# A change to a kernel

A Trainium2 kernel in Tile. Each change is traced through the code before it is run; then its result is given, and at the end why.

## The inputs

From the reference program:

~~~python
D_MODEL = 1024
BATCH = 1
SEQ = 4096
DEPTH = 1
CHUNK = 64
Q_BLOCK = 128
FOX_HEADS = 8
FOX_HEAD_DIM = 64
FOX_WIDTH = FOX_HEADS * FOX_HEAD_DIM
RET_HEADS = 4
RET_HEAD_DIM = 128
RET_WIDTH = RET_HEADS * RET_HEAD_DIM
D_MIX = FOX_WIDTH + RET_WIDTH
SPLIT_SIZES = [FOX_WIDTH, FOX_WIDTH, FOX_WIDTH, FOX_WIDTH, FOX_HEADS, RET_WIDTH, RET_WIDTH, RET_WIDTH, RET_WIDTH]
D_IN = sum(SPLIT_SIZES)
ROPE_BASE = 10000.0
NORM_EPS = 1e-6
GN_EPS = 1e-5
kernel_name = "hybrid_fox_retention_block"
_drawn_inputs = setup_inputs
def setup_inputs(seed: int = 0) -> dict:
    key = jax.random.key(seed)
    kx, kg1, kin, kfb, kout, kg2 = jax.random.split(key, 6)
    x = jax.random.normal(kx, (BATCH, SEQ, D_MODEL), jnp.float32)
    pre_norm_gain = 1.0 + 0.02 * jax.random.normal(kg1, (DEPTH, D_MODEL), jnp.float32)
    w_in = jax.random.normal(kin, (DEPTH, D_MODEL, D_IN), jnp.float32) * (D_MODEL ** -0.5)
    fox_forget_bias = jnp.linspace(1.0, 6.0, FOX_HEADS, dtype=jnp.float32)[None, :] + 0.01 * jax.random.normal(kfb, (DEPTH, FOX_HEADS), jnp.float32)
    w_out = jax.random.normal(kout, (DEPTH, D_MIX, D_MODEL), jnp.float32) * (D_MIX ** -0.5)
    post_norm_gain = 1.0 + 0.02 * jax.random.normal(kg2, (DEPTH, D_MODEL), jnp.float32)
    return {"x": x, "pre_norm_gain": pre_norm_gain, "w_in": w_in, "fox_forget_bias": fox_forget_bias, "w_out": w_out, "post_norm_gain": post_norm_gain}
def setup_inputs(seed=0):
    import zlib
    import numpy as np
    out = dict(_drawn_inputs(seed))
    spreads = {}
    factors = {}
    for name, (base, spread) in spreads.items():
        noise = np.random.default_rng([zlib.crc32(name.encode()), seed]).standard_normal(out[name].shape)
        drawn = base * np.exp(spread * noise) if base else spread * noise
        out[name] = __import__('jax').numpy.asarray(drawn.astype(out[name].dtype))
    for name, factor in factors.items():
        out[name] = (out[name] * factor).astype(out[name].dtype)
    return out
~~~

## The kernel

This version passes the check below. Parts that the changes do not touch are left out, as marked.

~~~python
import math
from contextlib import ExitStack
import concourse.bass as bass
import concourse.tile as tile
from concourse import mybir
from concourse._compat import with_exitstack
F32 = mybir.dt.float32
F32R = mybir.dt.float32r
F16 = mybir.dt.float16
BF16 = mybir.dt.bfloat16
AF = mybir.ActivationFunctionType
ALU = mybir.AluOpType
AX = mybir.AxisListType
D = 1024
KT = 8
FH = 8
RH = 4
NEG = -1.0e30
NORM_EPS = 1e-6
GN_EPS = 1e-5
PSHIFT = 24.0
PASSES = ((0, 0), (0, 1), (1, 0))
COST_MM = 216.0
PLO_POOL = (1,)
# ... lines 25 to 38 left out
):
    nc = tc.nc
    S = x.shape[1]
    NT = S // 128
    NB = S // 512
    x2 = x[0]
    w2 = w_in[0]
    wo2 = w_out[0]
    out2 = out[0]
    KC = max(8, NB + 1)
    BUFS = dict(w=8, xt=8, kc=KC, vt=KC, s4=5, xq=4, lq=2, s2=9, z1=5, pf=2, ph=5, pl=5, sm=13, cc=2, st=2, mx=2, pv=2, gen=2)
    sbp = ctx.enter_context(tc.tile_pool(name="sbp", bufs=1))
    psp = ctx.enter_context(tc.tile_pool(name="psp", bufs=1, space=bass.MemoryType.PSUM))
    drp = ctx.enter_context(tc.tile_pool(name="drp", bufs=1, space=bass.MemoryType.DRAM))
    cnt = [0]
    def SB(tag, shape, dt=F32):
        cnt[0] += 1
        return sbp.tile(shape, dt, tag=tag, name=f"{tag}_{cnt[0]}", bufs=BUFS.get(tag, 1))
    def PS(tag):
        cnt[0] += 1
        return psp.tile([128, 512], F32, tag=tag, name=f"{tag}_{cnt[0]}", bufs=BUFS[tag])
    def DR(name, shape, dt=F32):
        return drp.tile(shape, dt, tag=name, name=name)
    def f32(ap):
        return ap.bitcast(F32)
    def mm(o, lhsT, rhs, start, stop):
        nc.tensor.matmul(out=o, lhsT=lhsT, rhs=rhs, start=start, stop=stop, skip_group_check=True)
    def dma(o, i):
        nc.sync.dma_start(out=o, in_=i)
    chains = []
    def spawn(gen):
        if next(gen, None) is not None:
            chains.append(gen)
    def tick():
        for c in list(chains):
            if next(c, None) is None:
                chains.remove(c)
    def flush():
        while chains:
            tick()
    def tt(o, a, b, op):
        nc.vector.tensor_tensor(out=o, in0=a, in1=b, op=op)
    def ts(o, a, s1, s2, op0, op1):
        nc.vector.tensor_scalar(out=o, in0=a, scalar1=s1, scalar2=s2, op0=op0, op1=op1)
    def stt(o, a, s, b, op0, op1):
        nc.vector.scalar_tensor_tensor(out=o, in0=a, scalar=s, in1=b, op0=op0, op1=op1)
    XT = DR("XT", [NB, KT, 128, 2, 512])
    QL = [DR(f"QL{h}", [2, 64, S]) for h in range(FH)]
    KL = [DR(f"KL{h}", [2, 64, S]) for h in range(FH)]
    CK = DR("CK", [3, FH, S])
    ZO = DR("ZO", [3, 512])
    VD = [DR(f"VD{g}", [4, 128, NT, 129], F16) for g in range(2)]
    ZD = [DR(f"ZD{g}", [4, 128, NT, 64]) for g in range(2)]
    MX = [DR(f"MX{b}", [KT, 128, 4, 128]) for b in range(NB)]
# ... lines 93 to 106 left out
    vsc = [SB(f"vsc{g}", [128, 2]) for g in range(2)]
    state = [SB(f"state{h}", [128, 5, 128]) for h in range(2)]
    def setup():
        dma(gain, pre_gain[0].rearrange("(k p) -> p k", p=128))
        dma(csb, cst[:, 0:NC1])
    def setup2():
        dma(fbb, fbias[0:1, :].to_broadcast([128, FH]))
        nc.vector.memset(nhalf, -0.5)
        nc.vector.memset(onesr, 1.0)
        mk = SB("s2", [128, 2, 128])
        dma(mk, cst[:, NC1 : NC1 + 256].rearrange("p (a i) -> p a i", a=2))
        zo = SB("s2", [3, 512])
        nc.vector.memset(zo, 1.0)
        nc.vector.memset(zo[0:1], 0.0)
        dma(ZO, zo)
        on = SB("s2", [FH, 512])
        nc.vector.memset(on, 1.0)
        for b in range(NB):
            dma(CK[0, :, b * 512 : (b + 1) * 512], on)
        nc.vector.tensor_copy(out=idb, in_=idf)
        nc.vector.tensor_copy(out=maskT, in_=mk[:, 0, :])
        nc.vector.tensor_copy(out=maskM, in_=mk[:, 1, :])
    def w_raw(g, k):
        rows = slice(k * 128, (k + 1) * 128)
        raw = SB("s4", [128, 1024 + (FH if g == 0 else 0)])
        if g == 4:
            dma(raw, wo2[rows, :])
            return raw
        base = 0 if g < 2 else 2048 + FH
        src = w2[rows, base : base + 2048].rearrange("p (s c) -> p s c", s=4)[:, :, (g % 2) * 256 : (g % 2) * 256 + 256]
        if g == 0:
            dma(raw[:, 0:768].rearrange("p (s c) -> p s c", s=3), src[:, 0:3])
            dma(raw[:, 768:776], w2[rows, 2048 : 2048 + FH])
            dma(raw[:, 776:1032], src[:, 3])
        else:
            dma(raw.rearrange("p (s c) -> p s c", s=4), src)
        return raw
    def w_split(g, k, raw):
        wt = SB("w", [128, 2, 1024 + FH], F32R)
        n = raw.shape[1]
        hi, lo = wt[:, 0, 0:n], wt[:, 1, 0:n]
        if g == 4:
            nc.scalar.copy(out=hi, in_=raw)
            tt(lo, raw, f32(hi), ALU.subtract)
        else:
            gk = gain[:, k : k + 1]
            nc.scalar.activation(out=hi, in_=raw, func=AF.Copy, scale=gk)
            stt(lo, raw, gk, f32(hi), ALU.mult, ALU.subtract)
        return wt
    def v_scale(g, W):
        mk = SB("sm", [128, KT])
        for k in range(KT):
            nc.vector.tensor_reduce(out=mk[:, k : k + 1], in_=f32(W[k][:, 0, 512:768]), axis=AX.X, op=ALU.max, apply_absolute_value=True)
            if k + 1 < KT:
                yield 1
        m1 = SB("sm", [128, 1])
        nc.vector.tensor_reduce(out=m1, in_=mk, axis=AX.X, op=ALU.max)
        yield 1
        p = PS("gen")
        nc.tensor.transpose(p[0:1, 0:128], m1, idf)
        m2 = SB("sm", [1, 1])
        nc.vector.tensor_reduce(out=m2, in_=p[0:1, 0:128], axis=AX.X, op=ALU.max)
        yield 1
        ts(m2, m2, 1e-30, 1.0 / 32.0, ALU.max, ALU.mult)
        yield 1
        p2 = PS("gen")
        mm(p2[:, 0:1], onesr, m2, True, True)
        yield 1
        nc.vector.tensor_copy(out=vsc[g][:, 1:2], in_=p2[:, 0:1])
        nc.vector.reciprocal(out=vsc[g][:, 0:1], in_=p2[:, 0:1])
        yield 1
        ts(vsc[g][:, 0:1], vsc[g][:, 0:1], 0.5, None, ALU.mult, ALU.bypass)
    def a_load(b, n0, n1, tag="s4"):
        xs = []
        for t in range(n0, n1):
            xt_ = SB(tag, [128, D])
            dma(xt_, x2[b * 512 + t * 128 : b * 512 + (t + 1) * 128, :])
            xs.append(xt_)
        return xs
    def ptt(o, a, b, op):
        nc.gpsimd.tensor_tensor(out=o, in0=a, in1=b, op=op)
    def rstd_of(ss, n, scale, eps):
        v, r, a = (SB("sm", [128, 4])[:, 0:n] for _ in range(3))
        nc.gpsimd.tensor_scalar(out=v, in0=ss[:, 0:n], scalar1=scale, scalar2=eps, op0=ALU.mult, op1=ALU.add)
        ptt(r, v, nhalf[:, 0:n], ALU.pow)
        ptt(a, r, r, ALU.mult)
        ptt(a, a, v, ALU.mult)
        nc.gpsimd.tensor_scalar(out=a, in0=a, scalar1=-0.5, scalar2=1.5, op0=ALU.mult, op1=ALU.add)
        ptt(r, r, a, ALU.mult)
        return r
    def a_norm(xs):
        n = len(xs)
        ss = SB("sm", [128, 4])
        for t in range(n):
            junk = SB("s2", [128, D], BF16)
            nc.scalar.activation(out=junk, in_=xs[t], func=AF.Square, accum_out=ss[:, t : t + 1])
            yield 1
        r = rstd_of(ss, n, 1.0 / D, NORM_EPS)
        yield 1
        yield 1
        for t in range(n):
            ts(xs[t], xs[t], r[:, t : t + 1], None, ALU.mult, ALU.bypass)
            yield 1
    def split_bank(p, o):
        nc.scalar.copy(out=o[:, 0, :], in_=p)
        tt(o[:, 1, :], p, f32(o[:, 0, :]), ALU.subtract)
    def a_k(b, xs, t0, k, X):
        if t0 == 0:
            X.append(SB("kc" if b % 2 == 0 else "xt", [128, 2, 512], F32R))
        o = X[k]
        n = len(xs)
        p = PS("gen")
        for t in range(n):
            nc.tensor.transpose(p[:, t * 128 : (t + 1) * 128], xs[t][:, k * 128 : (k + 1) * 128], idf)
        sl = slice(t0 * 128, (t0 + n) * 128)
        nc.scalar.copy(out=o[:, 0, sl], in_=p[:, 0 : n * 128])
        yield 1
        tt(o[:, 1, sl], p[:, 0 : n * 128], f32(o[:, 0, sl]), ALU.subtract)
        if t0 + n == 4:
            for _ in range(3):
                yield 1
            dma(XT[b, k], f32(o))
    def xt_load(b, k):
        o = SB("xt", [128, 2, 512], F32R)
        dma(f32(o), XT[b, k])
        return o
    def unit(outs, lhs, rhss):
        for k in range(KT):
            for i, (pw, px) in enumerate(PASSES):
                for o, r in zip(outs, rhss):
                    mm(o, lhs(k, pw, px), r(k, pw, px), k == 0 and i == 0, k == KT - 1 and i == 2)
            yield k
    def unit_T(W, X, col, p):
        return unit([p], lambda k, pw, px: W[k][:, pw, col : col + 128], [lambda k, pw, px: X[k][:, px, :]])
    def unit_N(W, X, t, cols, ps):
        return unit(
            ps,
            lambda k, pw, px: X[k][:, px, t * 128 : (t + 1) * 128],
            [lambda k, pw, px, c=c: W[k][:, pw, c[0] : c[1]] for c in cols],
        )
    def evac_qk(p, g, b, j):
# ... lines 248 to 254 left out
        yield 1
        tt(lo, p, f32(hi), ALU.subtract)
        for _ in range(3):
            yield 1
        dst = QL if j < 2 else KL
        sl = slice(b * 512, (b + 1) * 512)
        for a in range(2):
            h = 4 * g + 2 * (j % 2) + a
            ps = slice(a * 64, (a + 1) * 64)
            if g == 0:
                dma(dst[h][ih, :, sl], f32(hi[ps]))
                dma(dst[h][1 - ih, :, sl], f32(lo[ps]))
            else:
                dma(dst[h][:, :, sl].rearrange("w p t -> p w t"), f32(st[ps]))
    def fox_stage():
        vst = SB("s4", [128, 4, 4, 129], F16)
        nc.gpsimd.memset(vst[:, :, :, 64:65], 1.0)
        return vst, [None]
    def evac_vz(pv_, pz, g, b, t, vst, zst, pf_=None, ff=None):
        if t % 2 == 0:
            zst[0] = SB("s2", [128, 4, 2, 64])
        zs = zst[0]
        f = vsc[g][:, 0:1]
        pvh = pv_.rearrange("p (h d) -> p h d", h=4)
        nc.scalar.activation(out=vst[:, :, t, 0:64], in_=pvh, func=AF.Copy, scale=f)
        th = SB("z1", [128, 256])
        nc.scalar.activation(out=th, in_=pz, func=AF.Tanh, scale=0.5)
        if pf_ is not None:
            tt(ff[:, t, :], pf_, fbb, ALU.add)
        yield 1
        stt(vst[:, :, t, 65:129], pvh, f, vst[:, :, t, 0:64], ALU.mult, ALU.subtract)
        stt(zs[:, :, t % 2, :], th.rearrange("p (h d) -> p h d", h=4), 1.0, pz.rearrange("p (h d) -> p h d", h=4), ALU.add, ALU.mult)
        for _ in range(3):
            yield 1
        if t % 2:
            dma(ZD[g][:, :, 4 * b + t - 1 : 4 * b + t + 1, :].rearrange("h p t d -> p h (t d)"), zs.rearrange("p h t d -> p h (t d)"))
        if t == 3:
            dma(VD[g][:, :, 4 * b : 4 * b + 4, :].rearrange("h p t d -> p h (t d)"), vst.rearrange("p h t d -> p h (t d)"))
    def forget_block(b, ff):
        n = 4 * FH
        f = ff.rearrange("p t h -> p (t h)")
        a = SB("sm", [128, n])
        e = SB("sm", [128, n])
        y = SB("sm", [128, n])
        q = SB("sm", [128, n])
        y2 = SB("sm", [128, n])
        yield 1
        yield 1
        stt(a, f, -1.0, f, ALU.mult, ALU.min)
        yield 1
        nc.scalar.activation(out=e, in_=a, func=AF.Exp)
        yield 1
        ts(y, e, 2.0, None, ALU.add, ALU.bypass)
        yield 1
        nc.vector.reciprocal(out=y, in_=y)
        yield 1
        tt(y, y, e, ALU.mult)
        yield 1
        tt(y2, y, y, ALU.mult)
        yield 1
        ts(q, y2, 1.0 / 17.0, None, ALU.mult, ALU.bypass)
        for c in (15.0, 13.0, 11.0, 9.0, 7.0, 5.0, 3.0):
            yield 1
            stt(q, q, 1.0 / c, y2, ALU.add, ALU.mult)
        yield 1
        stt(q, q, 1.0, y, ALU.add, ALU.mult)
        ts(a, f, 0.0, None, ALU.min, ALU.bypass)
        yield 1
        lf = SB("sm", [128, 4, FH])
        stt(lf.rearrange("p t h -> p (t h)"), q, -2.0, a, ALU.mult, ALU.add)
        yield 1
        yield 1
        p = PS("gen")
        for t in range(4):
            mm(p[0:FH, t * 128 : (t + 1) * 128], lf[:, t, :], tri, t == 0, t == 3)
        yield 1
        c = SB("s2", [FH, 512])
        carry = carries[-1]
        for t in range(4):
            sl = slice(t * 128, (t + 1) * 128)
            if t == 0 and carry is None:
                nc.vector.tensor_copy(out=c[:, sl], in_=p[0:FH, sl])
            else:
                prev = carry[:, 511:512] if t == 0 else c[:, t * 128 - 1 : t * 128]
                ts(c[:, sl], p[0:FH, sl], prev, None, ALU.add, ALU.bypass)
            yield 1
        carries.append(c)
        hi, lo = SB("xq", [FH, 512], F32R), SB("lq", [FH, 512], F32R)
        nc.scalar.activation(out=hi, in_=c, func=AF.Copy, scale=-8.0)
        yield 1
        stt(lo, c, -8.0, f32(hi), ALU.mult, ALU.subtract)
        for _ in range(3):
            yield 1
        dma(CK[1, :, b * 512 : (b + 1) * 512], f32(hi))
        dma(CK[2, :, b * 512 : (b + 1) * 512], f32(lo))
    carries = [None]
    def phase_f0():
        setup()
        xs = a_load(0, 0, 4, "xt")
        raws = [w_raw(0, 0), w_raw(0, 1)]
        setup2()
        spawn(a_norm(xs))
        flush()
        W = []
        X = []
        banks = [PS("st"), PS("st"), PS("mx"), PS("mx")]
        units = []
        vs = v_scale(0, W)
        for k in range(KT):
            W.append(w_split(0, k, raws[k]))
            if k + 2 < KT:
                raws.append(w_raw(0, k + 2))
            spawn(a_k(0, xs, 0, k, X))
            tick()
            if k == 0:
                units = [unit_T(W, X, j * 128, banks[j]) for j in range(4)]
            for u in units:
                next(u)
            next(vs)
        chains.append(vs)
        for j in range(4):
            spawn(evac_qk(banks[j], 0, 0, j))
            tick()
        for b in range(NB):
            more = b + 1 < NB
            nX = []
            todo = []
            if more:
                xa = a_load(b + 1, 0, 2)
                xb = a_load(b + 1, 2, 4)
                todo = [(xa, 0, k) for k in range(KT)] + [(xb, 2, k) for k in range(KT)]
            ff = SB("sm", [128, 4, FH])
            ticks = [0 if b else 16]
            def f0_tick():
                ticks[0] += 1
                n = ticks[0]
                tick()
                if more:
                    if n == 9 or (b == 0 and n == 17):
                        spawn(a_norm(xa))
                    if n == 18:
                        spawn(a_norm(xb))
                    if n >= 28 and (n % 2 == 0 or b == 0) and todo:
                        xs, t0, k = todo.pop(0)
                        spawn(a_k(b + 1, xs, t0, k, nX))
            if b:
                for j in range(4):
                    p = PS("st")
                    for k in unit_T(W, X, j * 128, p):
                        f0_tick()
                    spawn(evac_qk(p, 0, b, j))
            vst, zst = fox_stage()
            if not more:
                flush()
                attn_prologue()
            for t in range(4):
                pa = PS("mx")
                pb = PS("pv")
                last = not more and t == 3
                for k in unit_N(W, X, t, ((512, 776), (776, 1032)), [pa[:, 0:264], pb[:, 0:256]]):
                    f0_tick()
                    if last:
                        f1.pre(k)
                spawn(evac_vz(pa[:, 0:256], pb[:, 0:256], 0, b, t, vst, zst, pa[:, 256:264], ff))
            assert not todo
            spawn(forget_block(b, ff))
            X = nX
        flush()
    class Group:
        def __init__(self, g):
            self.g = g
            self.W, self.X, self.raws = [], [], []
            self.done = 0
        def pre(self, k):
            self.raws.append(w_raw(self.g, k))
            if k >= 1:
                self.W.append(w_split(self.g, k - 1, self.raws[k - 1]))
            if self.g < 4:
                self.X.append(xt_load(0, k))
        def finish_pre(self):
            for k in (KT - 1,):
                self.W.append(w_split(self.g, k, self.raws[k]))
    f1, r0, r1, og = Group(1), Group(2), Group(3), Group(4)
    nxt_group = {1: r0, 2: r1, 3: og}
    def group_blocks(G):
        X = G.X
        for b in range(NB):
            nX = []
            def hook(k, b=b, nX=nX):
                if b + 1 < NB:
                    nX.append(xt_load(b + 1, k))
                else:
                    nxt_group[G.g].pre(k)
            yield b, X, hook
            G.done = b + 1
            X = nX
    def fill_f1():
        G = f1
        G.finish_pre()
        W = G.W
        yield 10000.0
        spawn(v_scale(1, W))
        for b, X, hook in group_blocks(G):
            for j in range(4):
                p = PS("gen")
                for k in unit_T(W, X, j * 128, p):
                    yield 3 * COST_MM
                spawn(evac_qk(p, 1, b, j))
            vst, zst = fox_stage()
            for t in range(4):
                p = PS("gen")
                for k in unit_N(W, X, t, ((512, 1024),), [p]):
                    if t == 3:
                        hook(k)
                    yield 3 * COST_MM
                spawn(evac_vz(p[:, 0:256], p[:, 256:512], 1, b, t, vst, zst))
    def rope_evac(p, rp, o):
        t2 = SB("s2", [128, 512])
        tt(o, p, rp[:, 0, :], ALU.mult)
        yield 1
        tt(t2[0:64], p[64:128], rp[0:64, 1, :], ALU.mult)
        yield 1
        tt(t2[64:128], p[0:64], rp[64:128, 1, :], ALU.mult)
        yield 1
        tt(o, o, t2, ALU.add)
    def group_norm(o, b, h, zz):
        o3 = o.rearrange("p (c i) -> p c i", c=4)
        mv = SB("sm", [128, 4, 2])
        bs = SB("sm", [128, 4, 6])
        yield 1
        for c in range(4):
            nc.vector.bn_stats(out=bs[:, c, :], in_=o3[:, c, :])
            if c % 2:
                yield 1
        for c in range(4):
            nc.vector.bn_aggr(out=mv[:, c, :], in_=bs[:, c, :])
        yield 1
        r = rstd_of(mv[:, :, 1], 4, 1.0, epsp[:, h : h + 1])
        for _ in range(3):
            yield 1
        for c in range(4):
            ts(o3[:, c, :], o3[:, c, :], mv[:, c, 0:1], r[:, c : c + 1], ALU.subtract, ALU.mult)
            if c % 2:
                yield 1
        stt(o3, o3, 0.5, zz, ALU.mult, ALU.mult)
        yield 1
        yield 1
        dma(MX[b][4 + h], o3)
    def retention(b, g, hh, qT, kT, vt, zt):
        h = 2 * (g - 2) + hh
        cd = chunk_decay[h]
        cs = [slice(c * 128, (c + 1) * 128) for c in range(4)]
        vh = slice(hh * 128, (hh + 1) * 128)
        pt = PS("gen")
        for c in range(4):
            nc.tensor.transpose(pt[:, cs[c]], kT[:, cs[c]], idf)
        yield 4 * 109
        kd = SB("s2", [128, 512])
        nc.scalar.activation(out=kd, in_=pt, func=AF.Copy, scale=kdec[:, h : h + 1])
        yield 0
        psc = PS("gen")
        for c in range(4):
            mm(psc[:, cs[c]], kT[:, cs[c]], qT[:, cs[c]], c == 0, c == 3)
        yield 4 * 218
        sT = SB("s2", [128, 512])
        tt(
            sT.rearrange("p (c i) -> p c i", c=4),
            psc.rearrange("p (c i) -> p c i", c=4),
            dpt[:, h : h + 1, :].to_broadcast([128, 4, 128]),
            ALU.mult,
        )
        yield 0
        pu = PS("gen")
        for c in range(4):
            mm(pu[:, cs[c]], kd[:, cs[c]], vt[:, c, vh], c == 0, c == 3)
        yield 4 * 218
        sa = state[hh]
        sl5 = [(4 * b + c) % 5 for c in range(5)]
        if b == 0:
            nc.vector.memset(sa[:, 0, :], 0.0)
        for c in range(4):
            stt(sa[:, sl5[c + 1], :], sa[:, sl5[c], :], cd, pu[:, cs[c]], ALU.mult, ALU.add)
        yield 0
        po = PS("gen")
        for c in range(4):
            mm(po[:, cs[c]], sT[:, cs[c]], vt[:, c, vh], c == 0, False)
            mm(po[:, cs[c]], qT[:, cs[c]], sa[:, sl5[c], :], False, c == 3)
        yield 8 * 218
        o = SB("s2", [128, 512])
        nc.scalar.copy(out=o, in_=po)
        spawn(group_norm(o, b, h, zt[:, :, vh]))
        yield 0
    def evac_r(p, t, vt, zt):
        nc.scalar.copy(out=vt[:, t, :], in_=p[:, 0:256])
        th = SB("z1", [128, 256])
        nc.scalar.activation(out=th, in_=p[:, 256:512], func=AF.Tanh, scale=0.5)
        yield 1
        stt(zt[:, t, :], th, 1.0, p[:, 256:512], ALU.add, ALU.mult)
    def fill_r(G):
        g = G.g
        G.finish_pre()
        W = G.W
        yield 10000.0
        rets = []
        def pump(k):
            if k not in (3, 4, 6, 7):
                return 0
            while rets:
                c = next(rets[0], None)
                if c is not None:
                    return c
                rets.pop(0)
            return 0
        for b, X, hook in group_blocks(G):
            vt = SB("s4", [128, 4, 256])
            zt = SB("s4", [128, 4, 256])
            for t in range(4):
                p = PS("gen")
                for k in unit_N(W, X, t, ((512, 1024),), [p]):
                    yield 3 * COST_MM + pump(k)
                spawn(evac_r(p, t, vt, zt))
                if t == 2:
                    rp = SB("s4", [128, 2, 512])
                    dma(rp, rope[b])
            for hh in range(2):
                qk = []
                for j in (hh, 2 + hh):
                    p = PS("gen")
                    for k in unit_T(W, X, j * 128, p):
                        if j == 3:
                            hook(k)
                        yield 3 * COST_MM + pump(k)
                    o = SB("s2", [128, 512])
                    spawn(rope_evac(p, rp, o))
                    qk.append(o)
                rets.append(retention(b, g, hh, qk[0], qk[1], vt, zt))
        for _ in range(3):
            yield 1000.0
        while rets:
            yield 1000.0 + pump(3)
    items = [(h, qb) for h in range(FH) for qb in range(NB)]
    attn_done = {}
    chunks = {}
    chunk_list = [(h, c) for h in range(FH) for c in range(NB)]
    need_f1 = [lambda n: None]
    def load_chunk(h, c):
        if h >= 4:
            need_f1[0](c + 1)
        kc = SB("kc", [128, 2, 512], F32R)
        sl = slice(c * 512, (c + 1) * 512)
        dma(f32(kc[:, 0, :]), KL[h].rearrange("w p t -> (w p) t")[:, sl])
        dma(f32(kc[0:3, 1, :]), CK[:, h, sl])
        dma(f32(kc[3:67, 1, :]), KL[h][0, :, sl])
        vt = SB("vt", [128, 4, 129], F16)
        dma(vt, VD[h // 4][h % 4, :, 4 * c : 4 * c + 4, :])
        chunks[h, c] = (kc, vt)
    xqs = {}
    lqs = {}
    def load_x(n):
        if n >= len(items):
            return
        h, qb = items[n]
        if h >= 4:
            need_f1[0](qb + 1)
        xq = SB("xq", [128, 512], F32R)
        sl = slice(qb * 512, (qb + 1) * 512)
        dma(f32(xq[0:3, :]), ZO)
        dma(f32(xq[3:67, :]), QL[h][1, :, sl])
        xqs[n] = xq
    def load_lq(n):
        if n >= len(items):
            return
        h, qb = items[n]
        lq = SB("lq", [128, 512], F32R)
        dma(f32(lq), QL[h].rearrange("w p t -> (w p) t")[:, qb * 512 : (qb + 1) * 512])
        z = SB("z1", [128, 4, 64])
        dma(z, ZD[h // 4][h % 4, :, 4 * qb : 4 * qb + 4, :])
        lqs[n] = (lq, z)
    def max_tiles(n):
        if n >= len(items):
            return
        h, qb = items[n]
        xq = xqs[n]
        mrow = SB("mrow", [128, 4, NB])
        for t in range(4):
            for c in range(qb + 1):
                kc, _ = chunks[h, c]
                diag = c == qb
                w = 128 * (t + 1) if diag else 512
                wm = max(w, 256)
                p = PS("mx")
                mm(p[:, 0:wm], xq[0:67, t * 128 : (t + 1) * 128], kc[0:67, 1, 0:wm], True, not diag)
                if diag:
                    mm(p[:, w - 128 : w], idb, maskM, False, True)
                nc.vector.tensor_reduce(out=mrow[:, t, c : c + 1], in_=p[:, 0:w], axis=AX.X, op=ALU.max)
                yield 1
        spawn(max_row(xq, mrow, qb))
    def max_row(xq, mrow, qb):
        m4 = SB("sm", [128, 4])
        nc.vector.tensor_reduce(out=m4, in_=mrow[:, :, 0 : qb + 1], axis=AX.X, op=ALU.max, negate=True)
        for _ in range(3):
            yield 1
        p = PS("mx")
        for t in range(4):
            nc.tensor.transpose(p[0:1, t * 128 : (t + 1) * 128], m4[:, t : t + 1], idf)
        yield 1
        ts(xq[0:1, :], p[0:1, :], PSHIFT, None, ALU.add, ALU.bypass)
    def drain(gen):
        for _ in gen:
            pass
    cpos = [0]
    def attn_prologue():
        if NB > 2:
            for i in range(NB - 2):
                load_chunk(*chunk_list[i])
            cpos[0] = NB - 2
    def attention():
        while cpos[0] < min(len(chunk_list), BUFS["kc"]):
            load_chunk(*chunk_list[cpos[0]])
            cpos[0] += 1
        for n in range(4):
            load_x(n)
        for n in range(2):
            load_lq(n)
        drain(max_tiles(0))
        drain(max_tiles(1))
        flush()
        pvq = []
        LAG = 3
        def plo(kt):
            return nc.gpsimd.tensor_tensor if PLO_POOL[kt % len(PLO_POOL)] else nc.vector.tensor_tensor
        def emit_pv():
            it, kt, i, ph, pl, first, last = pvq.pop(0)
            h, qb = items[it["n"]]
            _, vt = chunks_use[it["n"], kt]
            if first:
                it["acc"] = [PS("pv"), PS("pv")]
            for t in range(max(0, i), 4):
                a = it["acc"][t // 2]
                o = (t % 2) * 256
                sl = slice(t * 128, (t + 1) * 128)
                v = vt[:, kt % 4, :]
                if first and t % 2 == 0:
                    mm(a[:, o : o + 129], ph[:, sl], v, True, False)
                    mm(a[:, o : o + 65], pl[:, sl], v[:, 0:65], False, i == t)
                else:
                    mm(a[:, o : o + 65], pl[:, sl], v[:, 0:65], False, False)
                    mm(a[:, o : o + 129], ph[:, sl], v, False, i == t)
            if qb == NB - 1 and kt % 4 == 3 and cpos[0] < len(chunk_list):
                load_chunk(*chunk_list[cpos[0]])
                cpos[0] += 1
            if i == 1 or last:
                b = 0 if i == 1 else 1
                if b == 0:
                    it["ac"] = SB("s2", [128, 4, 129])
                nc.scalar.copy(
                    out=it["ac"][:, 2 * b : 2 * b + 2, :],
                    in_=it["acc"][b].rearrange("p (t d) -> p t d", t=2)[:, :, 0:129],
                )
            if last:
                spawn(finish_item(it))
        def finish_item(it):
            h, qb = items[it["n"]]
            ac = it["ac"]
            z = it["z"]
# ... lines 720 to 729 left out
            for _ in range(3):
                yield 1
            dma(MX[qb][h // 2][:, :, (h % 2) * 64 : (h % 2) * 64 + 64], o)
            attn_done[h, qb] = True
        chunks_use = {}
        for n, (h, qb) in enumerate(items):
            xq = xqs.pop(n)
            lq, z = lqs.pop(n)
            it = dict(n=n, z=z)
            mg = max_tiles(n + 2)
            nm = 4 * (items[n + 2][1] + 1) + 1 if n + 2 < len(items) else 0
            steps = 4 * (qb + 1)
            em = 0
            for kt in range(steps):
                c, kk = kt // 4, kt % 4
                kc, vt = chunks[h, c]
                chunks_use[n, kt] = (kc, vt)
                i = kt - 4 * qb
                q0 = max(0, i) * 128
                qm = min(q0, 256)
                st = PS("st")
                mm(st[:, qm:512], kc[0:67, 1, kk * 128 : (kk + 1) * 128], xq[0:67, qm:512], True, False)
                mm(st[:, qm:512], kc[:, 0, kk * 128 : (kk + 1) * 128], lq[:, qm:512], False, i < 0)
                if i >= 0:
                    mm(st[:, q0 : q0 + 128], idb, maskT, False, True)
                pf = SB("pf", [128, 512])
                ph = SB("ph", [128, 512], F16)
                pl = SB("pl", [128, 512], F16)
                nc.scalar.activation(out=pf[:, q0:512], in_=st[:, q0:512], func=AF.Exp, scale=0.125)
                nc.scalar.activation(out=ph[:, q0:512], in_=st[:, q0:512], func=AF.Exp, scale=0.125)
                plo(kt)(out=pl[:, q0:512], in0=pf[:, q0:512], in1=ph[:, q0:512], op=ALU.subtract)
                pvq.append((it, kt, i, ph, pl, kt == 0, kt == steps - 1))
                tgt = (nm * (kt + 1)) // steps
                while em < tgt:
                    em += 1
                    next(mg, None)
                if kt % 2 and len(pvq) > LAG:
                    emit_pv()
                    emit_pv()
                yield 1000.0 * (512 - q0) / 512
            drain(mg)
            load_x(n + 4)
            load_lq(n + 2)
        while pvq:
            emit_pv()
    def fill_o():
        G = og
        G.finish_pre()
        W = G.W
        gb = SB("s4", [128, D])
        dma(gb, post_gain[0:1, :].to_broadcast([128, D]))
        yield 10000.0
        banks = [0]
        def bank():
            banks[0] += 1
            return PS("gen" if attn_alive[0] else ("gen", "st", "mx")[banks[0] % 3])
        def load_mx(n):
            mxt = SB("s4", [128, KT, 128])
            dma(mxt, MX[n // 4][:, :, n % 4, :].rearrange("e p d -> p e d"))
            mxs[n] = mxt
        def ready(n):
            return all((h, n // 4) in attn_done for h in range(FH))
        def fetch(n):
            while len(mxs) < 2 and mpos[0] < NT and mpos[0] <= n and ready(mpos[0]):
                load_mx(mpos[0])
                mpos[0] += 1
        mxs = {}
        mpos = [0]
        def prep(n):
            mxt = mxs.pop(n)
            X = []
            for half in range(2):
                p = bank()
                for e in range(4):
                    nc.tensor.transpose(p[:, e * 128 : (e + 1) * 128], mxt[:, half * 4 + e, :], idf)
                o = SB("xt", [128, 2, 512], F32R)
                split_bank(p, o)
                X += [o[:, :, e * 128 : (e + 1) * 128] for e in range(4)]
                yield 440
            Xs[n] = X
        def o_half(p, y, ss, hf, gb):
            junk = SB("s2", [128, 512], BF16)
            nc.scalar.activation(out=junk, in_=p, func=AF.Square, accum_out=ss[:, hf : hf + 1])
            tt(y[:, hf * 512 : (hf + 1) * 512], p, gb[:, hf * 512 : (hf + 1) * 512], ALU.mult)
            yield 1
        def o_final(y, ss, xr, r0_):
            yield 1
            ptt(ss[:, 2:3], ss[:, 0:1], ss[:, 1:2], ALU.add)
            r = rstd_of(ss[:, 2:3], 1, 1.0 / D, NORM_EPS)
            for _ in range(3):
                yield 1
            stt(y, y, r[:, 0:1], xr, ALU.mult, ALU.add)
            yield 1
            dma(out2[r0_ : r0_ + 128, :], y)
        Xs = {}
        for n in range(NT):
# ... lines 826 to 838 left out
            X = Xs.pop(n)
            nxt = None
            for hf in range(2):
# ... lines 842 to 849 left out
                ):
                    yield 3 * COST_MM
                    if nxt is not None and k in (1, 4):
                        yield next(nxt)
                spawn(o_half(p, y, ss, hf, gb))
            if nxt is not None:
                next(nxt, None)
            spawn(o_final(y, ss, xr, r0_))
        flush()
    attn_alive = [True]
    def fillers():
        yield from fill_f1()
        yield from fill_r(r0)
        yield from fill_r(r1)
        yield from fill_o()
    with tc.manual_schedule():
        phase_f0()
        fg = fillers()
        alive = [True]
        def step_fill():
            try:
                tick()
                return next(fg)
            except StopIteration:
                alive[0] = False
                return -1
        def need(n):
            while f1.done < n and alive[0]:
                step_fill()
            flush()
        need_f1[0] = need
        RATIO = 1.18
        credit = 0.0
        for c in attention():
            tick()
            credit = min(credit + c * RATIO, 4000.0)
            while credit > 0 and alive[0]:
                u = step_fill()
                if u < 0:
                    break
                credit -= u
        attn_alive[0] = False
        flush()
        while alive[0]:
            if step_fill() < 0 and alive[0]:
# ... lines 895 to 904 left out
    rope = np.ascontiguousarray(tab.reshape(2, 128, S // 512, 512).transpose(2, 1, 0, 3))
# ... lines 906 to 913 left out
        same = (ii // 64) == (jj // 64)
# ... lines 915 to 923 left out
_INS = ["x", "pre_norm_gain", "w_in", "fox_forget_bias", "w_out", "post_norm_gain"]
def kernel(**inputs):
# ... lines 926 to 933 left out
    rope, cst, decay = _constants(shape[1])
    named = [(n, inputs[n]) for n in _INS] + [("rope", rope), ("cst", cst)]
    for name, a in named:
        a = _np.ascontiguousarray(a)
        arrays[f"in_{name}_dram"] = a
        args.append(nc.dram_tensor(f"in_{name}_dram", a.shape, _mybir.dt.from_np(a.dtype), kind="ExternalInput").ap())
    out = nc.dram_tensor("out_0_dram", shape, _mybir.dt.from_np(_np.dtype("float32")), kind="ExternalOutput").ap()
# ... lines 941 to 945 left out
~~~

## The check

Each version is built for the chip and then run in the instruction-level simulator with its race detector on. The run must end, and the outputs must be finite and agree with the reference within bounds. A version can fail by a data race, a semaphore race, a deadlock, NaN or inf, wrong values, a read of memory that it has not written, or a refusal by the build. The simulator fills memory that was never written with NaN and refuses most reads of bytes that still belong to an earlier tile. Tile gives a tile its slot at its first write; tiles of one tag take their slots in the order in which the code first writes them, while other ready work may be reordered; a deadlock over slots is found when the kernel is built. The race detector takes semaphore waits and drains, with what follows from them, as order. Queue order serves between TensorE's matmuls and transposes, except in the row-tile case below; on another engine it does not order a compute instruction's write after an earlier compute instruction's read, whatever the distance. It also counts as data races, when nothing orders them, two engines on one PSUM bank and 32-partition quadrant, reads included; two matmuls from different row tiles of one tiling mode into one bank and quadrant; and two Pool instructions in which different Q7 cores both read or both write the same 16 partitions, the cores being counted from each operand's start partition. A wait on an engine's compute instruction covers its earlier compute instructions. Most reads of SBUF or PSUM bytes last written under another tensor's name are refused, padding included.

## Change 1, to the kernel above

~~~diff
--- before.py
+++ after.py
@@ -46,7 +46,7 @@
     wo2 = w_out[0]
     out2 = out[0]
     KC = max(8, NB + 1)
-    BUFS = dict(w=8, xt=8, kc=KC, vt=KC, s4=5, xq=4, lq=2, s2=9, z1=5, pf=2, ph=5, pl=5, sm=13, cc=2, st=2, mx=2, pv=2, gen=2)
+    BUFS = dict(w=8, xt=8, kc=KC, vt=KC, s4=5, xq=4, lq=2, s2=9, z1=5, pf=2, ph=5, pl=5, sm=13, cc=2, st=4, pv=2, gen=2)
     sbp = ctx.enter_context(tc.tile_pool(name="sbp", bufs=1))
     psp = ctx.enter_context(tc.tile_pool(name="psp", bufs=1, space=bass.MemoryType.PSUM))
     drp = ctx.enter_context(tc.tile_pool(name="drp", bufs=1, space=bass.MemoryType.DRAM))
@@ -266,6 +266,7 @@
                 dma(dst[h][1 - ih, :, sl], f32(lo[ps]))
             else:
                 dma(dst[h][:, :, sl].rearrange("w p t -> p w t"), f32(st[ps]))
+        stored.add((j, g, b))
     def fox_stage():
         vst = SB("s4", [128, 4, 4, 129], F16)
         nc.gpsimd.memset(vst[:, :, :, 64:65], 1.0)
@@ -289,6 +290,7 @@
         if t % 2:
             dma(ZD[g][:, :, 4 * b + t - 1 : 4 * b + t + 1, :].rearrange("h p t d -> p h (t d)"), zs.rearrange("p h t d -> p h (t d)"))
         if t == 3:
+            stored.add(("v", g, b))
             dma(VD[g][:, :, 4 * b : 4 * b + 4, :].rearrange("h p t d -> p h (t d)"), vst.rearrange("p h t d -> p h (t d)"))
     def forget_block(b, ff):
         n = 4 * FH
@@ -347,7 +349,9 @@
             yield 1
         dma(CK[1, :, b * 512 : (b + 1) * 512], f32(hi))
         dma(CK[2, :, b * 512 : (b + 1) * 512], f32(lo))
+        stored.add(("c", b))
     carries = [None]
+    stored = set()
     def phase_f0():
         setup()
         xs = a_load(0, 0, 4, "xt")
@@ -357,7 +361,7 @@
         flush()
         W = []
         X = []
-        banks = [PS("st"), PS("st"), PS("mx"), PS("mx")]
+        banks = [PS("st"), PS("st"), PS("st"), PS("st")]
         units = []
         vs = v_scale(0, W)
         for k in range(KT):
@@ -406,9 +410,9 @@
             vst, zst = fox_stage()
             if not more:
                 flush()
-                attn_prologue()
+                load_ready()
             for t in range(4):
-                pa = PS("mx")
+                pa = PS("st")
                 pb = PS("pv")
                 last = not more and t == 3
                 for k in unit_N(W, X, t, ((512, 776), (776, 1032)), [pa[:, 0:264], pb[:, 0:256]]):
@@ -419,7 +423,6 @@
             assert not todo
             spawn(forget_block(b, ff))
             X = nX
-        flush()
     class Group:
         def __init__(self, g):
             self.g = g
@@ -452,10 +455,11 @@
         G = f1
         G.finish_pre()
         W = G.W
-        yield 10000.0
-        spawn(v_scale(1, W))
+        yield 20000.0
         for b, X, hook in group_blocks(G):
             for j in range(4):
+                if b == 0 and j == 1:
+                    spawn(v_scale(1, W))
                 p = PS("gen")
                 for k in unit_T(W, X, j * 128, p):
                     yield 3 * COST_MM
@@ -556,9 +560,11 @@
         W = G.W
         yield 10000.0
         rets = []
+        fresh = [None]
         def pump(k):
-            if k not in (3, 4, 6, 7):
+            if k not in (3, 4, 6, 7) or (rets and rets[0] is fresh[0] and k < 6):
                 return 0
+            fresh[0] = None
             while rets:
                 c = next(rets[0], None)
                 if c is not None:
@@ -588,18 +594,30 @@
                     spawn(rope_evac(p, rp, o))
                     qk.append(o)
                 rets.append(retention(b, g, hh, qk[0], qk[1], vt, zt))
+                fresh[0] = rets[-1]
         for _ in range(3):
             yield 1000.0
         while rets:
-            yield 1000.0 + pump(3)
+            yield 1000.0 + pump(6)
     items = [(h, qb) for h in range(FH) for qb in range(NB)]
     attn_done = {}
     chunks = {}
     chunk_list = [(h, c) for h in range(FH) for c in range(NB)]
-    need_f1 = [lambda n: None]
+    def is_stored(h, b):
+        g = h // 4
+        return all(x in stored for x in [("c", b), ("v", g, b)] + [(j, g, b) for j in range(4)])
+    freed = [0]
+    def load_ready():
+        while cpos[0] < min(len(chunk_list), BUFS["kc"] + freed[0]) and is_stored(*chunk_list[cpos[0]]):
+            load_chunk(*chunk_list[cpos[0]])
+            cpos[0] += 1
+    def get_chunk(h, c):
+        while (h, c) not in chunks:
+            if not is_stored(h, c):
+                push(h)
+            load_ready()
+        return chunks[h, c]
     def load_chunk(h, c):
-        if h >= 4:
-            need_f1[0](c + 1)
         kc = SB("kc", [128, 2, 512], F32R)
         sl = slice(c * 512, (c + 1) * 512)
         dma(f32(kc[:, 0, :]), KL[h].rearrange("w p t -> (w p) t")[:, sl])
@@ -614,8 +632,8 @@
         if n >= len(items):
             return
         h, qb = items[n]
-        if h >= 4:
-            need_f1[0](qb + 1)
+        while not is_stored(h, qb):
+            push(h)
         xq = SB("xq", [128, 512], F32R)
         sl = slice(qb * 512, (qb + 1) * 512)
         dma(f32(xq[0:3, :]), ZO)
@@ -638,11 +656,11 @@
         mrow = SB("mrow", [128, 4, NB])
         for t in range(4):
             for c in range(qb + 1):
-                kc, _ = chunks[h, c]
+                kc, _ = get_chunk(h, c)
                 diag = c == qb
                 w = 128 * (t + 1) if diag else 512
                 wm = max(w, 256)
-                p = PS("mx")
+                p = PS("st")
                 mm(p[:, 0:wm], xq[0:67, t * 128 : (t + 1) * 128], kc[0:67, 1, 0:wm], True, not diag)
                 if diag:
                     mm(p[:, w - 128 : w], idb, maskM, False, True)
@@ -652,9 +670,9 @@
     def max_row(xq, mrow, qb):
         m4 = SB("sm", [128, 4])
         nc.vector.tensor_reduce(out=m4, in_=mrow[:, :, 0 : qb + 1], axis=AX.X, op=ALU.max, negate=True)
-        for _ in range(3):
-            yield 1
-        p = PS("mx")
+        for _ in range(5):
+            yield 1
+        p = PS("st")
         for t in range(4):
             nc.tensor.transpose(p[0:1, t * 128 : (t + 1) * 128], m4[:, t : t + 1], idf)
         yield 1
@@ -663,22 +681,16 @@
         for _ in gen:
             pass
     cpos = [0]
-    def attn_prologue():
-        if NB > 2:
-            for i in range(NB - 2):
-                load_chunk(*chunk_list[i])
-            cpos[0] = NB - 2
     def attention():
-        while cpos[0] < min(len(chunk_list), BUFS["kc"]):
-            load_chunk(*chunk_list[cpos[0]])
-            cpos[0] += 1
+        load_ready()
         for n in range(4):
             load_x(n)
         for n in range(2):
             load_lq(n)
         drain(max_tiles(0))
         drain(max_tiles(1))
-        flush()
+        for _ in range(7):
+            tick()
         pvq = []
         LAG = 3
         def plo(kt):
@@ -700,9 +712,9 @@
                 else:
                     mm(a[:, o : o + 65], pl[:, sl], v[:, 0:65], False, False)
                     mm(a[:, o : o + 129], ph[:, sl], v, False, i == t)
-            if qb == NB - 1 and kt % 4 == 3 and cpos[0] < len(chunk_list):
-                load_chunk(*chunk_list[cpos[0]])
-                cpos[0] += 1
+            if qb == NB - 1 and kt % 4 == 3:
+                freed[0] += 1
+            load_ready()
             if i == 1 or last:
                 b = 0 if i == 1 else 1
                 if b == 0:
@@ -742,7 +754,7 @@
             em = 0
             for kt in range(steps):
                 c, kk = kt // 4, kt % 4
-                kc, vt = chunks[h, c]
+                kc, vt = get_chunk(h, c)
                 chunks_use[n, kt] = (kc, vt)
                 i = kt - 4 * qb
                 q0 = max(0, i) * 128
@@ -760,13 +772,15 @@
                 plo(kt)(out=pl[:, q0:512], in0=pf[:, q0:512], in1=ph[:, q0:512], op=ALU.subtract)
                 pvq.append((it, kt, i, ph, pl, kt == 0, kt == steps - 1))
                 tgt = (nm * (kt + 1)) // steps
+                cost = 2 * (512 - qm) * 0.42 + (56 if i >= 0 else 0)
                 while em < tgt:
                     em += 1
-                    next(mg, None)
+                    cost += 216 * (next(mg, None) or 0)
                 if kt % 2 and len(pvq) > LAG:
-                    emit_pv()
-                    emit_pv()
-                yield 1000.0 * (512 - q0) / 512
+                    for _ in range(2):
+                        cost += 88 * (4 - max(0, pvq[0][2]))
+                        emit_pv()
+                yield cost
             drain(mg)
             load_x(n + 4)
             load_lq(n + 2)
@@ -782,7 +796,7 @@
         banks = [0]
         def bank():
             banks[0] += 1
-            return PS("gen" if attn_alive[0] else ("gen", "st", "mx")[banks[0] % 3])
+            return PS("gen" if attn_alive[0] else ("gen", "st", "st")[banks[0] % 3])
         def load_mx(n):
             mxt = SB("s4", [128, KT, 128])
             dma(mxt, MX[n // 4][:, :, n % 4, :].rearrange("e p d -> p e d"))
@@ -862,22 +876,22 @@
         yield from fill_r(r0)
         yield from fill_r(r1)
         yield from fill_o()
+    fg = fillers()
+    alive = [True]
+    def step_fill():
+        try:
+            tick()
+            return next(fg)
+        except StopIteration:
+            alive[0] = False
+            return -1
+    def push(h):
+        if h < 4 or not alive[0]:
+            tick()
+        else:
+            step_fill()
     with tc.manual_schedule():
         phase_f0()
-        fg = fillers()
-        alive = [True]
-        def step_fill():
-            try:
-                tick()
-                return next(fg)
-            except StopIteration:
-                alive[0] = False
-                return -1
-        def need(n):
-            while f1.done < n and alive[0]:
-                step_fill()
-            flush()
-        need_f1[0] = need
         RATIO = 1.18
         credit = 0.0
         for c in attention():
~~~

### Trace

1. The diff, hunk by hunk.
- `BUFS`: tag `mx` goes, `st` grows from 2 to 4.
- `evac_qk`, `evac_vz`, `forget_block`: add to a Python set `stored`.
- `phase_f0`: `banks` all from `st`; `load_ready()` replaces `attn_prologue()`; `pa` from `st`; the closing `flush()` is removed.
- `fill_f1`: first yield is 20000, `v_scale(1, W)` is spawned at b=0, j=1.
- `fill_r`: `fresh` delays a new retention's first pump; the tail uses `pump(6)`.
- `is_stored`, `load_ready`, `get_chunk`, `push`: replace `need`; they govern `kc`/`vt` loads and `load_x`.
- `max_tiles`, `max_row`: PSUM from `st`, two more yields.
- `attention`: seven ticks replace `flush()`; `freed` counts chunks; the yielded cost is new.
- `bank()` uses `st`; `step_fill` moves up.

2. PSUM space. Before: st 2 + mx 2 + pv 2 + gen 2 = 8 banks. After: 4 + 2 + 2 = 8. Is any `PS("mx")` left in print? `banks`, `pa`, `max_tiles`, `max_row` and `bank()` are all changed. Space fits exactly.

3. `stored` against the DMA. `stored.add(("v", g, b))` stands before `dma(VD...)`, but no yield separates them, so no load can be emitted between. The ZD stores come earlier still. `(j, g, b)` and `("c", b)` follow their DMAs. `is_stored` asks for all six names, so a load is always emitted after its store, and Tile tracks the DRAM tiles. Closed.

4. Chunk caps. `load_ready` allows 9 + `freed` chunks. Can `get_chunk` spin for ever? Item (h,7) needs chunk (h+1,1) in `max_tiles`; nm = 9, steps = 32, so its second tile comes at kt=7. The pv entries run two behind: kt=3 emits 0 and 1, kt=5 emits 2 and 3, so `freed` is raised at kt=5. The chunk is in by kt=7. In the last block of `phase_f0`, chunks (0,0) to (0,6) are stored, seven loads, while the `kc` tiles of X for b=6 have had their last reads emitted. No spin there.

5. `max_row` for items 0 and 1. The spawn reaches yield 1; ticks 1 to 4 reach yield 5; tick 5 transposes; tick 6 writes `xq[0:1]`. Seven ticks suffice, so row 0 is written before item 0 reads it.

6. The removed `flush()` at the end of `phase_f0`. What did it finish? `spawn(forget_block(7, ff))` is the last call of the last block, so the chain has only reached its first yield. It later takes `hi, lo = SB("xq", ...), SB("lq", ...)`. Those tags have 4 and 2 slots, and attention fills them with `load_x(0..3)` and `load_lq(0..1)`. At which tick is `hi` written, and which `xq` tiles live then?

7. Yields of `forget_block` before `hi`: 2 at the top, one each after `a`, `e`, `ts y`... By number: y1, y2, a, y3, e, y4, y, y5, reciprocal, y6, mul, y7, y2-square, y8, the seven-term loop y9 to y15, y16, y17, `lf`, y18, y19, matmuls, y20, four carries y21 to y24, then `hi`. The spawn stands at y1, so tick 24 issues the `nc.scalar.activation(out=hi, ...)`.

8. Ticks. Attention's opening gives 7; `load_x(0..3)` calls no `push`, since blocks 0 to 3 are stored. After the first yield: main tick 8, then `step_fill` tick 9, which returns 20000.
Item 0, kt=0 costs 430+56+3·216 = 1134, so credit is about 1338 − 20000 = −18662. Later costs times 1.18:
- item 0: 1212, 1084, 1812, giving about −14554;
- item 1 (8 steps, two tiles a step): 1017, 1329, 1017, 1848, 1083, 1787, 830, 1557, giving about −4086;
- item 2: 762, 1329, 1017, giving −978, then 1848 at kt=3.

So no filler ticks come between step 1 and step 16. Step 16 is item 2, kt=3 (4 + 8 + 4), and its main tick is 9 + 15 = 24. `hi` is emitted right there.

9. Slots at that point. `load_x(4)` ran after item 0 and `load_x(5)` after item 1; blocks 4 and 5 were stored, so nothing delayed them. The `xq` tiles of items 2, 3, 4 and 5 hold all 4 slots, in order before `hi`. Items 3 to 5 end later still, so the earliest release is item 2's `xq`, whose last readers are the matmuls `xq[0:67, qm:512]` of kt=4 to 11, all emitted after `hi`.

10. Does this close a cycle? The kernel runs under `tc.manual_schedule()`, so each engine's queue takes the printed order. ScalarE then stands at `hi`, and the Trainium skill's PSUM page says that the ScalarE, VectorE and GpSimd queues are strict FIFO. The exps of kt=4 onward sit behind it: `nc.scalar.activation(out=pf[:, q0:512], in_=st[...])`. They alone free the `st` banks of those steps. TensorE can fill at most 4 `st` banks before kt=11, the `max_tiles(4)` tiles taking some of them too. So:
- `hi` waits for the kt=11 matmul;
- that matmul waits for an `st` bank;
- the bank waits for an exp behind `hi`.

A cycle over slots, on every run of this order.

11. Could reordering free it? If the rest of item 2's work were moved ahead of `hi` and `lo`, item 2 would end and `hi` would get its slot, since nothing in item 2 reads `CK` of block 7. The cycle therefore rests on the order named by `manual_schedule`, whose body is not printed. `lo` has the same shape: items 2 and 3 hold both `lq` slots.

12. The remaining places. `v_scale(1, W)` spawned at j=1: `evac_vz` for g=1 reads `vsc[1]` only after four `unit_T` of 8 yields each; about 24 ticks remain against v_scale's 13 steps, so it is written first. `pump` with `fresh`: `pump(6)` passes the guard, so the tail loop ends. `bank()` picks `st` twice in three once attention has ended, which only shares slots.

13. Weighing. The only fault followed to an end is the slot cycle: `forget_block(7)` asks for an `xq` slot in the middle of item 2, whose own `xq` must be released first, with ScalarE blocked between. Under the manual order it is certain and is found at the build, before any value is computed. The forecast is a deadlock; the remaining doubt is how far the builder may reorder.

Verdict before the run: it deadlocks (chance of passing: 11 in 100).

### Result

The version deadlocked.

~~~text
DeadlockException: Deadlock detected!
Tile xq_832_5066 (needed by I-5068, InstActivation from kernel.py::345) is waiting for a slot of tag 'xq' of pool 'sbp' (bufs=4); all of that tag's slots are held by xq_683_4550, xq_684_4553, xq_741_4745, xq_802_4967.
Tile st_845_5111 (needed by I-5112, InstMatmult from kernel.py::65) is waiting for a slot of tag 'st' of pool 'psp' (bufs=4); all of that tag's slots are held by st_834_5069, st_836_5084, st_840_5093, st_841_5102.
If the tiles on a line above must be live at the same time, raise bufs= for their tag or give some of them another tag.
  line 955, in kernel: with _tile.TileContext(nc) as tc:
~~~

## Trying a fix

Steps 6 to 10 found it: `xq_832_5066` is `hi` of `forget_block(7)`, the four `xq` holders are the tiles of items 2 to 5, and `st_845_5111` is the blocked matmul's bank. A repair must take `hi` and `lo` off the attention tags; `s2` has matching size and nine slots.

~~~diff
--- before.py
+++ after.py
@@ -342,5 +342,5 @@
             yield 1
         carries.append(c)
-        hi, lo = SB("xq", [FH, 512], F32R), SB("lq", [FH, 512], F32R)
+        hi, lo = SB("s2", [FH, 512], F32R), SB("s2", [FH, 512], F32R)
         nc.scalar.activation(out=hi, in_=c, func=AF.Copy, scale=-8.0)
         yield 1
~~~

The order of emission and the space total stay as they were, since both tiles need 2048 bytes and `s2` already holds `[128, 4, 129]` in float32. Around item 2 the printed `s2` tiles are two carries, `hi`, `lo` and a few `ac`, fewer than nine, and the `CK` stores release the pair. The risks are `s2` use in left-out lines, and a later fault hidden so far, such as `max_row` needing six ticks before a short item ends. Chance of passing: 77 in 100.

The patched version passed the check.

The run confirms that taking `hi` and `lo` off the attention tags clears the deadlock; the patched version was not run on a chip. The patch cures the fault and gives up no part of the change: the forget tail still overlaps attention, using two `s2` slots for a while. The "must" before the run was too strong: the closing `flush()` of the earlier kernel also avoids this wait, at the price of the overlap, and the message names a larger `bufs=` as another way. Moving `lo` was not tested alone. After an item (h,7), `max_row` gets five main ticks and still needs a filler tick for its sixth.

## Why change 1 failed

The deciding rule, from the check and the message: first writes within a tag keep the code's order, and a slot cycle stops the build. A tile must not wait for its slot on a release that comes only after work queued behind its own first write.

In the earlier passing kernel the closing `flush()` ran `forget_block(7, ff)` to its end, so `hi` and `lo` were written before `load_x(0)` and `load_lq(0)` and their slots came free for attention.

On a chip. The build stops while the instructions are being ordered, so no program exists and nothing reaches a chip.

The trace in hindsight. The forecast of a deadlock was right, by the right cause. Steps 6 to 10 decided it; recounted, step 7's tick 24 and step 8's credits hold.

Step 12 is false in "about 24 ticks remain": 24 `unit_T` yields plus 8 of `unit_N` come before `evac_vz`, so at least 32, against 13; its conclusion stands.

Step 10's "each engine's queue takes the printed order" was a guess at the builder; the deadlock supports it and settles step 11's doubt. Step 10 follows only ScalarE; the `st` banks that `max_row` and `max_tiles` take after `hi` wait as well, for VectorE reads queued behind the write of `lo`, which reads `hi`.

Step 11's `lq` shape is real in the code; the patched version moves `lo` to `s2` as well.

To carry over. When a flush is removed and a generator may finish later, list each pool tag it has still to allocate, and check whether the consumers that now run first hold all those slots until work queued behind it.
